# A change to a kernel

A Trainium2 kernel in raw Bass. Each change is traced through the code before it is run; then its result is given, and at the end why.

## The inputs

From the reference program:

~~~python
D_MODEL = 2048
BATCH = 1
SEQ = 256
DEPTH = 1
MIX_WIDTH = D_MODEL
HEAD_DIM = 128
DELTA_WIDTH = MIX_WIDTH // 2
N_DELTA_HEADS = DELTA_WIDTH // HEAD_DIM
DILATED_WIDTH = MIX_WIDTH - DELTA_WIDTH
N_DILATED_HEADS = DILATED_WIDTH // HEAD_DIM
DILATION_PAIRS = ((128, 1), (512, 4), (2048, 16))
N_BRANCH = 3
ATTN_BLOCK = 128
DELTA_CHUNK = 64
SHORT_CONV_WIDTH = 5
FFN_CONV_WIDTH = 3
D_FF = 5632
ROPE_THETA = 500000.0
ROT_DIM = HEAD_DIM // 4
NORM_EPS = 1e-6
NEG_INF = -1e30
PROJ_WIDTH = 4 * DELTA_WIDTH + 4 * N_DELTA_HEADS + 3 * N_BRANCH * DILATED_WIDTH
CTX_LEN = 256
GRID_W = 64
W_BRANCH = D_MODEL // 2
NA_HEADS = 16
NA_HEAD_DIM = W_BRANCH // NA_HEADS
NA_WIN_H = 8
NA_WIN_W = 16
POOL_WINDOWS = (2, 4, 8, 16)
POOL_GROUPS = len(POOL_WINDOWS)
POOL_GROUP_DIM = W_BRANCH // POOL_GROUPS
RWKV_HEAD_DIM = 64
RWKV_HEADS = W_BRANCH // RWKV_HEAD_DIM
RWKV_LORA = 64
RMS_EPS = 1e-6
LNX_EPS = 64e-5
NEG_INF_2 = -1e30
D_IN = int(sum(IN_SIZES))
def setup_inputs(seed=0):
    out = dict(first_inputs(seed))
    for name, value in second_inputs(seed + 1).items():
        if name != "x":
            out[name + "_2"] = value
    return out
def setup_inputs(seed=0):
    import zlib
    import numpy as np
    out = dict(_drawn_inputs(seed))
    spreads = {}
    factors = {'norm_mix_w': 3.861,
     'delta_norm_w': 6.03,
     'norm_ffn_w': 3.936,
     'norm_final_w': 2.72,
     'norm_g_2': 3.874,
     'b_mod_2': 3.989,
     'na_rpb_2': 200.0,
     'pool_scale_2': 17.894,
     'rw_w2_2': 8.0,
     'rw_k_k_2': 38.0,
     'rw_k_a_2': 4.713,
     'rw_lnx_g_2': 64.0,
     'rw_lnx_b_2': 200.0}
    for name, (base, spread) in spreads.items():
        noise = np.random.default_rng([zlib.crc32(name.encode()), seed]).standard_normal(out[name].shape)
        drawn = base * np.exp(spread * noise) if base else spread * noise
        out[name] = jnp.asarray(drawn.astype(out[name].dtype))
    for name, factor in factors.items():
        out[name] = (out[name] * factor).astype(out[name].dtype)
    return out
~~~

## The kernel

This version passes the check below. Parts that the changes do not touch are left out, as marked.

~~~python
import concourse.bass as bass
from concourse import mybir
import numpy as np
F32 = mybir.dt.float32
FR = mybir.dt.float32r
I32 = mybir.dt.int32
ACT = mybir.ActivationFunctionType
ALU = mybir.AluOpType
AX = mybir.AxisListType
P = 128
D = 2048
KT = D // P
T = 256
TT = T // P
HEADS = 8
# ... lines 16 to 20 left out
NBR = 3
# ... lines 22 to 48 left out
def at(p, add=0, div=1, mul=1):
# ... lines 50 to 52 left out
def constants():
# ... lines 54 to 57 left out
    c["ident"] = np.eye(P)
# ... lines 59 to 104 left out
def dilated_masks():
    q = np.arange(T)[:, None]
    k = np.arange(T)[None, :]
    out = np.zeros((P, TT, NBR, T), np.float32)
# ... lines 109 to 114 left out
def program(nc, a, out):
    base = -(-nc.sbuf_base // 64) * 64
    sems, mem = {}, {}
    def S(name):
        if name not in sems:
            sems[name] = nc.alloc_semaphore(name)
        return sems[name]
# ... lines 122 to 132 left out
    C = lambda name, j=0, n=P: consts[:, cc[name][0] + j * n:cc[name][0] + (j + 1) * n]
    C64 = lambda name, j=0: C(name, j, CHUNK)
# ... lines 135 to 177 left out
    b4 = lambda i: banks[i][:, :].rearrange("p (m c) -> p m c", m=4)
# ... lines 179 to 427 left out
    def start_sum(pe):
        pe.wait_ge(S("sq_added"), 1)
        nc.tensor.matmul(banks[0][:, 0:T], C("ones"), sq[:, 0, :], start=True, stop=True).then_inc(S("ss_ready"), 1)
    def gates_turn(pe):
        pe.wait_ge(S("gate_step"), 1)
        for t in range(TT):
            last = nc.tensor.transpose(banks[0][:, t * P:(t + 1) * P], qkv[:, 0, t * P:(t + 1) * P], C("ident"))
# ... lines 435 to 463 left out
    def delta_pe(pe, it, fill):
# ... lines 465 to 473 left out
        for b in range(4):
            last = nc.tensor.matmul(banks[b][:, :], C("ones"), sq[:, 2 * b:2 * b + 2, :], start=True, stop=True)
        last.then_inc(S("head_ss"), 1)
        pe.wait_ge(S("gcur_ready"), n1(1, 1))
        for t in range(TT):
            for d in range(2):
                g = gcur[:, t, d, :]
                for k, m in enumerate((C("upto", d), C("before", 1 - d), C("chunk", 0), C("chunk", 1))):
# ... lines 482 to 486 left out
        for j in range(4):
            for t in range(TT):
                nc.tensor.transpose(b4(t)[:, j, :], qkv[:, 8 + j, t * P:(t + 1) * P], C("ident"))
                last = nc.tensor.transpose(b4(2 + t)[:, j, :], qkv[:, 4 + j, t * P:(t + 1) * P], C("ident"))
# ... lines 491 to 494 left out
        for tau in range(2):
# ... lines 496 to 499 left out
            for d in range(2):
                ts = delta_tile(d, tau) * P
                for j in range(4):
                    nc.tensor.matmul(b4(d)[:, j, :], gcur[:, ts // P, d, j:j + 1].to_broadcast([P, P]),
                                     C("upto", d), start=True, stop=True)
# ... lines 505 to 513 left out
            for c in range(2):
# ... lines 515 to 520 left out
                for j in range(4):
                    for d in range(2):
                        ts = delta_tile(d, tau) * P + r0(d)
                        last = nc.tensor.matmul(b4(d)[own(d), j, :], qkv[:, 4 + j, ts:ts + CHUNK], state(tau, c)[:, d, j, :],
# ... lines 525 to 528 left out
                for j in range(4):
                    for d in range(2):
                        last = nc.tensor.matmul(b4(2 + d)[own(d), j, :], jX[own(d), 4 * d + j, :], Rr[own(d), d, j, :],
# ... lines 532 to 535 left out
                for j in range(4):
                    for d in range(2):
                        last = nc.tensor.matmul(b4(4 + d)[:, j, :], Kt[own(d), d, j, :], Vn[own(d), d, j, :],
# ... lines 539 to 543 left out
            for j in range(4):
                for c in range(2):
                    for d in range(2):
                        ts = part(c ^ d)
                        last = nc.tensor.matmul(b4(d)[:, j, ts], state(tau, c)[:, d, j, :], qdec[:, d, j, ts],
                                                start=j == 0 and c == 0, stop=False, skip_group_check=True)
            last.then_inc(S("o_part"), 1)
            for c in range(2):
                pe.wait_ge(S("o_part"), n2(c + 1, 2))
                for j in range(4):
                    for d in range(2):
                        ts = part(c ^ d)
                        last = nc.tensor.matmul(b4(d)[:, j, ts], Vn[ts, d, j, :], QKT[ts, 4 * d + j, :],
# ... lines 557 to 563 left out
        for b in range(2):
            last = nc.tensor.matmul(banks[b][:, :], C("ones"), sq[:, 2 * b:2 * b + 2, :], start=True, stop=True)
# ... lines 566 to 570 left out
    def delta_act(act, it, fill):
# ... lines 572 to 601 left out
        for t in range(TT):
            nc.scalar.copy(vtok[:, t], b4(t))
            last = nc.scalar.copy(ktok[:, t], b4(2 + t))
        last.then_inc(S("delta_ready"), 1)
        F(2)
        for tau in range(2):
            for d in range(2):
                act.wait_ge(S("pairs_ready"), at((tau * 2 + d + 1, it, 4)))
                nc.scalar.activation(qdec[:, d], b4(d), ACT.Exp).then_inc(S("edec_ready"), 1)
# ... lines 611 to 614 left out
            for c in range(2):
                F(1)
                for d in range(2):
# ... lines 618 to 623 left out
                    for j in range(4):
                        last = nc.scalar.activation(Vn[rows, d, j, :], b4(2 + d)[rows, j, :], ACT.Copy,
# ... lines 626 to 636 left out
    def delta_dve(dve, ch, it, fill):
# ... lines 638 to 712 left out
        for t in range(TT):
            nc.vector.tensor_tensor(shift[:, t], sums[:, 0, t].rearrange("p d (j c) -> p d j c", c=1).to_broadcast([P, 2, 4, CHUNK]),
                                    C("open").rearrange("p (d a c) -> p d a c", d=2, a=1).to_broadcast([P, 2, 4, CHUNK]),
# ... lines 716 to 719 left out
        for tau in range(2):
            for d in range(2):
                ti = delta_tile(d, tau)
                dve.wait_ge(S("edec_ready"), at((tau * 2 + d + 1, it, 4)))
                for c in range(2):
                    last = nc.vector.tensor_tensor(gam[part(c), 4 * d:4 * d + 4, :], b4(d)[part(c), :, part(c)],
# ... lines 726 to 737 left out
            for c in range(2):
                nxt = (1, 2, 0, 1)[2 * tau + c]
                for d in range(2):
# ... lines 741 to 744 left out
                    for j in range(4):
                        last = nc.vector.scalar_tensor_tensor(Rr[rows, d, j, :], b4(d)[rows, j, :],
# ... lines 747 to 750 left out
                for d in range(2):
# ... lines 752 to 754 left out
                    for j in range(4):
                        last = nc.vector.scalar_tensor_tensor(Sv[:, nxt, d, j, :], state(tau, c)[:, d, j, :],
                                                              esum[:, 2 + ck, ti, d, j:j + 1], b4(4 + d)[:, j, :],
# ... lines 758 to 763 left out
            for d in range(2):
# ... lines 765 to 767 left out
                if tau == 0:
                    nc.vector.tensor_copy(o, b4(d)).then_inc(S("o_read"), 1)
                else:
                    nc.vector.tensor_tensor(o, b4(d), o, ALU.add).then_inc(S("o_read"), 1)
# ... lines 772 to 793 left out
    mask3 = place("mask3", D0, [P, TT, NBR, T])
    QK = [place(f"QK{u}", D0 + 6 + 6 * u, [P, 2 * NBR, T]) for u in range(2)]
    VC = [place(f"VC{u}", D0 + 18 + 3 * u, [P, NBR, T]) for u in range(2)]
    VT = place("VT", D0 + 24, [P, NBR, TT, P])
    Sc = place("Sc", D0 + 27, [P, TT, NBR * T])
    PT = place("PT", D0 + 33, [P, NBR * TT, T])
    cosb = place("cosb", D0 + 39, [64, T])
    sinb = place("sinb", D0 + 40, [64, T])
    rot = place("rot", D0 + 72.5, [64, 2 * NBR, T])
# ... lines 803 to 858 left out
    qkv_d = nc.dram_tensor("qkv_d", [HEADS, P, 9, T], F32, kind="Internal").ap()
    MIX0 = (0, 18, 36, 72)
    MODS = {n: m for m, n in enumerate(list(range(0, 17)) + list(range(18, 35)) + list(range(36, 50)))}
    LAST = HEADS - 1
# ... lines 863 to 875 left out
    def mix_store(sp, n):
        if n < 9 * LAST:
            sp.wait_ge(S("ev_ready"), n + 1)
            sp.dma_start(qkv_d[n // 9, :, part_index(n), :], EV[n // 36][:, n % 4, :]).then_inc(S(f"ev_stored{n % 4}"), 16)
    def mix_pe(pe, seg):
        for n in range(MIX0[seg], MIX0[seg + 1]):
# ... lines 882 to 885 left out
            for q in range(4):
# ... lines 887 to 905 left out
                if q == 2 and n > MIX0[seg] and n - 1 in MODS:
                    pe.wait_ge(S("mod_copied"), MODS[n - 1] + 1)
                    nc.tensor.matmul(banks[7 - s][:, 384:386], modS[seg // 2][:, :], C("fold", 0, 2),
                                     start=True, stop=True).then_inc(S("mod_folded"), 1)
                yield
    def mix_evict(dve, n):
        p = mpanel(n)
        dve.wait_ge(S("panel_used"), at(p, 3))
        if n >= 9 * LAST:
            if n == 9 * LAST:
                dve.wait_ge(S("scored"), HEADS - 2)
                dve.wait_ge(S("v_turned"), HEADS - 2)
            i = part_index(n)
            dst = QK[LAST % 2][:, i, :] if i < 6 else VC[LAST % 2][:, i - 6, :]
        else:
            if n >= 4:
                dve.wait_ge(S(f"ev_stored{n % 4}"), 16 * (n // 4))
            dst = EV[n // 36][:, n % 4, :]
        nc.vector.tensor_tensor(dst, pbank(p), RS[n // 36][:, :], ALU.mult).then_inc(S("ev_ready"), 1)
    def mod_copy(act, n):
        act.wait_ge(S("ev_ready"), n + 1)
        act.wait_ge(S("mod_used"), MODS[n] + 1)
        nc.scalar.copy(modS[n // 36][:, :], banks[6 + mpanel(n)[0] % 2][:, T:T + P]).then_inc(S("mod_copied"), 1)
    def mix_free(act, n):
        act.wait_ge(S("ev_ready"), n + 1)
        act.sem_inc(S("proj_read"), 1)
    def mix_act(act, seg):
        for n in range(MIX0[seg], MIX0[seg + 1]):
            p = mpanel(n)
            s = (p[0] + 1) % 2
            for q in range(4):
                if n > MIX0[seg]:
                    if q == 1 and n - 1 in MODS:
                        mod_copy(act, n - 1)
                    if q == 1 and n - 1 not in MODS:
                        mix_free(act, n - 1)
                    if q == 3 and n - 1 in MODS:
                        act.wait_ge(S("mod_folded"), MODS[n - 1] + 1)
                        nc.scalar.copy(MOD[:, MODS[n - 1], :], banks[6 + s][:, 384:386]).then_inc(S("proj_read"), 1)
                    if q == 0:
                        act.wait_ge(S(f"panel_loaded{s}"), at(ahead(p, 1), 1, 2, 16))
                        act.wait_ge(S("panel_used"), at(p, 2))
                    c = slice(512 * q, 512 * q + 512)
                    nc.scalar.copy(w_hi[:, s, c], ring[:, s, c]).then_inc(S("panel_hi"), 1)
                yield
        mix_free(act, n)
        act_split(act, ahead(p))
    def mix_dve(dve, seg):
        for n in range(MIX0[seg], MIX0[seg + 1]):
            p = mpanel(n)
            s = (p[0] + 1) % 2
            for q in range(4):
                if n > MIX0[seg]:
                    if q == 0:
                        mix_evict(dve, n - 1)
                    dve.wait_ge(S("panel_hi"), at(p, 1, 1, 4) + q + 1)
                    c = slice(512 * q, 512 * q + 512)
                    last = nc.vector.tensor_tensor(w_lo[:, s, c], ring[:, s, c], w_hi[:, s, c].bitcast(F32), ALU.subtract)
                    if q == 3:
                        last.then_inc(S("panel_split"), 1)
                yield
        mix_evict(dve, n)
        dve_split(dve, ahead(p))
    def s_out(q, b):
        return banks[2 * q][:, b * T:(b + 1) * T] if b < 2 else banks[1][:, q * T:(q + 1) * T]
    PARTS = ((0, 8), (8, 14), (14, 16))
    mx_two = place("mx_two", D0 + 48.5, [P, 2, KT, T], FR)
    mx_hi, mx_lo = mx_two[:, 0], mx_two[:, 1]
    sqw = place("sqw", D0, [P, 2, T])
    sqw_sum = place("sqw_sum", D0 + 2, [P, T])
    def squares_sum(pe, total, two, nth):
        pe.wait_ge(S("sq_added"), 1 + (KT - 2) * nth)
        nc.tensor.matmul(banks[0][:, 0:T], C("ones"), total, start=True, stop=False)
        pe.wait_ge(S("sq_ready"), 4 + KT * nth)
        nc.tensor.matmul(banks[0][:, 0:T], C("ones"), two[:, (KT - 1) % 2, :], start=False, stop=True).then_inc(S("ss_ready"), 1)
    def square_act(act, k, total, two, nth):
        if k >= 3:
            act.wait_ge(S("sq_added"), 1 + (KT - 2) * nth + k - 2)
        nc.scalar.activation(two[:, k % 2, :] if k else total, x[:, k, :], ACT.Square).then_inc(S("sq_ready"), 1)
    def square_add(dve, k, total, two, nth):
        if 1 <= k <= KT - 2:
            dve.wait_ge(S("sq_ready"), 4 + KT * nth + k + 1)
            if k > 1:
                dve.wait_ge(S("sq_added"), 1 + (KT - 2) * nth + k - 1)
            nc.vector.tensor_tensor(total, total, two[:, k % 2, :], ALU.add).then_inc(S("sq_added"), 1)
    def wout_tiles(pe, k0, k1):
        for j in range(2):
            p = (first["wout"] + j, None, 0)
            s = p[0] % 2
            if k0 == 0:
                pe.wait_ge(S("panel_split"), at(p, 3))
                pe.wait_ge(S("proj_read"), at(p, 1))
            for k in range(k0, k1):
                hi, lo = w_hi[:, s, k * P:(k + 1) * P], w_lo[:, s, k * P:(k + 1) * P]
                last = wide_tile(wide(p), hi, lo, mx_two[:, :, k, :], k == 0, k == KT - 1)
            if k1 == KT:
# ... lines 1002 to 1007 stand in the diff
                for _ in fill:
                    pass
                pe.wait_ge(S("proj_read"), at(mpanel(71), 3))
            else:
                pe.wait_ge(S(f"dil_loaded{u}"), 32 * (h // 2 + 1))
# ... lines 1013 to 1018 stand in the diff
                pe.wait_ge(S("pt_ready"), 2 * h)
            for q in range(TT):
                for b in range(NBR):
# ... lines 1022 to 1034 stand in the diff
            F(10)
            for q in range(TT):
                pe.wait_ge(S("p_ready"), 2 * h + q + 1)
                for m in range(2 * NBR):
                    o = b4(2 * q)[:, m, :] if m < 4 else b4(1)[:, 2 * q + m - 4, :]
                    last = nc.tensor.transpose(o, Sc[:, q, m * P:(m + 1) * P], C("ident"))
            last.then_inc(S("p_turned"), 1)
            F(4)
            pe.wait_ge(S("pt_ready"), 2 * h + 2)
            pe.wait_ge(S("vtok_ready"), h + 1)
            if h:
                pe.wait_ge(S("dil_out"), h)
            for m in range(2 * NBR):
                last = nc.tensor.matmul(banks[3][:, 0:T], VT[:, m // 2, m % 2, :], PT[:, m, :],
                                        start=m == 0, stop=m == 2 * NBR - 1)
            last.then_inc(S("dil_mixed"), 1)
            F(2)
        pe.wait_ge(S("whole_ready"), 3)
        wout_tiles(pe, 14, KT)
    def whole_act(act, i):
        k = slice(*PARTS[i])
        nc.scalar.copy(mx_hi[:, k, :], mixed[:, k, :]).then_inc(S("whole_hi"), 1)
    def whole_dve(dve, i):
        k = slice(*PARTS[i])
        dve.wait_ge(S("whole_hi"), i + 1)
        nc.vector.tensor_tensor(mx_lo[:, k, :], mixed[:, k, :], mx_hi[:, k, :].bitcast(F32),
                                ALU.subtract).then_inc(S("whole_ready"), 1)
    def dil_act(act, fill):
        F = filler(fill)
        def swap(h, half):
            if half == 0 and h:
                act.wait_ge(S("roped"), h)
            if half == 0 and h < LAST:
                act.wait_ge(S(f"dil_loaded{h % 2}"), 32 * (h // 2 + 1))
            r = slice(32 * half, 32 * half + 32)
            q = slice(32 - 32 * half, 64 - 32 * half)
            nc.scalar.copy(rot[r, :, :], QK[h % 2][q, :, :]).then_inc(S("qk_swapped"), 1)
        swap(0, 0)
        swap(0, 1)
        for h in range(HEADS):
            if h == LAST:
                for _ in fill:
                    pass
                act.wait_ge(S("ev_ready"), 9 * HEADS)
                swap(h, 0)
                swap(h, 1)
                act.wait_ge(S("dil_out"), LAST - 1)
                whole_act(act, 1)
            F(4)
            act.wait_ge(S("v_turned"), h + 1)
            if h:
                act.wait_ge(S("dil_mixed"), h)
            nc.scalar.copy(VT[:, 0:2].rearrange("p b t c -> p (b t) c"), b4(4))
            nc.scalar.copy(VT[:, 2], b4(5)[:, 0:2, :]).then_inc(S("vtok_ready"), 1)
            F(3)
            if h + 2 < LAST:
                swap(h + 1, 0)
            F(1)
            for q in range(TT):
                act.wait_ge(S("max_ready"), 2 * h + q + 1)
                nc.scalar.activation(Sc[:, q, :], Sc[:, q, :], ACT.Exp, bias=amax[:, q:q + 1],
                                     accum_out=asum[:, q:q + 1]).then_inc(S("exp_ready"), 1)
                F(2)
            if h + 2 < LAST:
                swap(h + 1, 1)
            F(2)
            act.wait_ge(S("p_turned"), h + 1)
            for q in range(TT):
                nc.scalar.copy(PT[:, 0:4, q * P:(q + 1) * P], b4(2 * q))
                nc.scalar.copy(PT[:, 4:6, q * P:(q + 1) * P], b4(1)[:, 2 * q:2 * q + 2, :]).then_inc(S("pt_ready"), 1)
            if h + 2 == LAST:
                swap(h + 1, 0)
                swap(h + 1, 1)
                F(6)
            else:
                F(6)
            if h == 3:
                whole_act(act, 0)
        act.wait_ge(S("dil_out"), HEADS)
        whole_act(act, 2)
    def dil_dve(dve, ch, fill):
        F = filler(fill)
        dve.wait_ge(S("angles"), 4)
        nc.vector.tensor_copy(cosb[:, :], cos0[:, :])
        nc.vector.tensor_copy(RS[1][:, :], RS[0][:, :])
        ch(nc.vector.tensor_scalar(sinb[:, :], sin0[:, :], one("sign")[0:64, :], None, ALU.mult))
        three = lambda ap: ap.rearrange("p (a t) -> p a t", a=1).to_broadcast([64, NBR, T])
        def rope(h, F):
            for b in (0, NBR):
                qk, ro = QK[h % 2][0:64, b:b + NBR, :], rot[:, b:b + NBR, :]
                if b == 0:
                    dve.wait_ge(S("qk_swapped"), 2 * h + 2)
                nc.vector.tensor_tensor(qk, qk, three(cosb[:, :]), ALU.mult)
                F(1)
                ch(nc.vector.tensor_tensor(ro, ro, three(sinb[:, :]), ALU.mult))
                F(1)
                last = nc.vector.tensor_tensor(qk, qk, ro, ALU.add)
                if b == 0:
                    F(1)
            last.then_inc(S("roped"), 1)
            F(1)
        still = lambda n: None
        rope(0, still)
        for h in range(HEADS):
            u = h % 2
            if h == LAST:
# ... lines 1141 to 1146 stand in the diff
            dve.wait_ge(S("scored"), h + 1)
            for q in range(TT):
                mk = mask3[:, q].rearrange("p b t -> p (b t)")
                nc.vector.scalar_tensor_tensor(Sc[:, q, 0:512], banks[2 * q][:, :], QSCALE, mk[:, 0:512],
                                               ALU.mult, ALU.add)
                ch(nc.vector.scalar_tensor_tensor(Sc[:, q, 512:768], s_out(q, 2), QSCALE,
                                                  mk[:, 512:768], ALU.mult, ALU.add))
                m = amax[:, q:q + 1]
# ... lines 1155 to 1162 stand in the diff
                ch(nc.vector.reciprocal(r, asum[:, q:q + 1]))
                nc.vector.tensor_scalar(Sc[:, q, :], Sc[:, q, :], r, None, ALU.mult).then_inc(S("p_ready"), 1)
                F(2)
            if h + 2 < LAST:
                rope(h + 1, F)
            elif h + 1 < LAST:
                F(4)
                rope(h + 1, still)
                F(2)
            else:
                F(6)
            if h == 3:
                whole_dve(dve, 0)
            dve.wait_ge(S("dil_mixed"), h + 1)
            nc.vector.tensor_copy(mixed[:, HEADS + h, :], banks[3][:, 0:T]).then_inc(S("dil_out"), 1)
            F(2)
        whole_dve(dve, 2)
    def dil_pool(pool):
        pool.wait_ge(S("delta_done"), 3)
        pool.dma_start(mask3[:, :, :, :], a["mask3"]).then_inc(S("side_loaded"), 16)
        for h in range(LAST):
            u = h % 2
            for r in range(4):
                pool.wait_ge(S(f"ev_stored{r}"), 16 * ((9 * h + 8 - r) // 4 + 1))
            if h >= 2:
                pool.wait_ge(S("scored"), h - 1)
                pool.wait_ge(S("v_turned"), h - 1)
            pool.dma_start(QK[u][:, :, :], qkv_d[h, :, 0:6, :]).then_inc(S(f"dil_loaded{u}"), 16)
            pool.dma_start(VC[u][:, :, :], qkv_d[h, :, 6:9, :]).then_inc(S(f"dil_loaded{u}"), 16)
    def add_pe(pe):
        for k in range(2, KT):
            p = (first["wout"] + k, None, 0)
            project_wide(pe, p, mx_two)
        squares_sum(pe, sqw_sum[:, :], sqw, 1)
    def add_act(act):
        for k in range(KT):
            p = (first["wout"] + k, None, 0)
            act.wait_ge(S("proj_read"), at(p, 3))
            split_act(act, k, g_ffn)
            tick(act, act_split, p)
            square_act(act, k, sqw_sum[:, :], sqw, 0)
        root_act(act, 2, RS[2][:, :])
    def add_dve(dve, ch):
        for k in range(KT):
            p = (first["wout"] + k, None, 0)
            square_add(dve, k - 1, sqw_sum[:, :], sqw, 0)
            dve.wait_ge(S("panel_used"), at(p, 3))
            ch(nc.vector.tensor_tensor(x[:, k, :], wide(p)[:, 0, :], x[:, k, :], ALU.add))
            nc.vector.tensor_tensor(x[:, k, :], wide(p)[:, 1, :], x[:, k, :], ALU.add).then_inc(S("proj_read"), 1)
            split_dve(dve, KT + k + 1, k, g_ffn)
            tick(dve, dve_split, p)
        root_dve(dve, ch, 2, RS[2][:, :])
    h_two = place("h_two", W0 + 16, [P, 2, FT, T], FR)
    h_hi, h_lo = h_two[:, 0], h_two[:, 1]
    fraw = place("fraw", W0 + 104, [P, 2, 2, T + 2])
    fcv = place("fcv", W0 + 108.25, [P, 2, 2, T])
    fpart = place("fpart", W0 + 112.25, [P, T])
    def up_pe(pe):
        for k in range(2 * FT):
            p = (first["up"] + k, None, 0)
            project_wide(pe, p, x_two)
    def up_act(act):
        def high(i):
            act.wait_ge(S("up_prod"), i + 1)
            nc.scalar.copy(h_hi[:, i, :], fcv[:, i % 2, 0, :]).then_inc(S("up_hi"), 1)
        for i in range(FT):
            for g in range(2):
                p = (first["up"] + 2 * i + g, None, 0)
                act.wait_ge(S("panel_used"), at(p, 3))
                if i or g:
                    act.wait_ge(S("proj_read"), at(p, 2))
                nc.scalar.copy(fpart[:, :], wide(p)[:, 1, :]).then_inc(S("up_part"), 1)
                tick(act, act_split, p)
                if g == 1 and i:
                    high(i - 1)
                if g == 0:
                    act.wait_ge(S("up_conv"), 2 * i + 1)
                    nc.scalar.activation(fcv[:, i % 2, 0, :], fcv[:, i % 2, 0, :], ACT.Silu).then_inc(S("up_silu"), 1)
        high(FT - 1)
    def up_dve(dve, ch):
# ... lines 1243 to 1297 left out
    def down_sum(pe):
        pe.wait_ge(S("down_added"), KT - 2)
        for b in range(2):
            nc.tensor.matmul(banks[b][:, 0:T], C("ones"), sqd_sum[:, b, :], start=True, stop=False)
        pe.wait_ge(S("sq_down"), KT)
        for b in range(2):
            last = nc.tensor.matmul(banks[b][:, 0:T], C("ones"), sqd[:, b, :], start=False, stop=True)
# ... lines 1305 to 1311 left out
    def ctx_sum(pe, j):
        pe.wait_ge(S("ctx_folded"), j + 1)
        nc.tensor.matmul(banks[2][:, 0:T], C("ones"), sqc[:, 0, :], start=j == 0, stop=j == 3).then_inc(S("ctx_sum"), 1)
# ... lines 1315 to 1356 left out
    def down_act(act):
# ... lines 1358 to 1372 left out
        nc.scalar.activation(scratch, C("ones")[:, 0:1], ACT.Sqrt)
# ... lines 1374 to 1450 left out
    def na_v_rows(pe, i):
# ... lines 1452 to 1455 left out
        for t in range(4):
            last = nc.tensor.transpose(b4(4)[:, t, :], NAV[u][:, t * P:(t + 1) * P], C("ident"))
# ... lines 1458 to 1468 left out
    def na_turn_p(pe, i):
        for h in range(2):
            for q in range(TT):
                pe.wait_ge(S("np_ready"), 4 * i + 2 * h + q + 1)
                for m in range(4):
                    last = nc.tensor.transpose(b4(2 * h + q)[:, m, :], NSc[:, h, q, m * P:(m + 1) * P], C("ident"))
# ... lines 1475 to 1534 left out
    def na_copy_p(act, i):
        for h in range(2):
            for q in range(TT):
                act.wait_ge(S("np_turned"), 4 * i + 2 * h + q + 1)
                nc.scalar.copy(NPT[:, h, :, q * P:(q + 1) * P], b4(2 * h + q)).then_inc(S("npt_ready"), 1)
    def na_act(act):
        for i in range(WT):
            u = i % 2
            for j in range(4):
                p, kind = na_panel(i, j), na_kind(i, j)
                if kind == 3:
                    nc.scalar.activation(scratch, C("ones")[:, 0:1], ACT.Silu)
# ... lines 1547 to 1560 left out
            nc.scalar.copy(NVT[u][:, :, :], b4(4)).then_inc(S("nvt_ready"), 1)
# ... lines 1562 to 1626 left out
    def pool_turn(pe, g):
        pe.wait_ge(S("proj_read"), at((first["pool"] + 4 * g + 1, None, 0), 3))
        for c in range(2):
            for t in range(TT):
                last = nc.tensor.transpose(banks[0][:, t * T + c * P:t * T + (c + 1) * P], PU[:, c, t * P:(t + 1) * P], C("ident"))
# ... lines 1632 to 1670 left out
    def pool_act(act):
        for n in range(16):
# ... lines 1673 to 1686 left out
            if n == 1:
                nc.scalar.activation(scratch, C("ones")[:, 0:1], ACT.Silu)
# ... lines 1689 to 1758 left out
    def kk_sum(pe, kt):
# ... lines 1760 to 1762 left out
        nc.tensor.matmul(banks[0][:, :], C("pairs"), SQb[:, :], start=True, stop=True).then_inc(S("kk_summed"), 1)
    def v_turn(pe, kt):
        u = kt % 2
        pe.wait_ge(S("v_mirrored"), kt + 1)
        for b in range(4):
            nc.tensor.transpose(b4(2)[:, b, :], KS[u][:, 4, b * P:(b + 1) * P], C("ident"))
            last = nc.tensor.transpose(b4(3)[:, b, :], Vr[:, b * P:(b + 1) * P], C("ident"))
# ... lines 1770 to 1787 left out
    def v_copy(act, kt):
        u = kt % 2
        act.wait_ge(S("v_turned2"), kt + 1)
        nc.scalar.copy(VS[u][:, 0:4, :], b4(2))
        nc.scalar.copy(VS[u][:, 4:8, :], b4(3)).then_inc(S("kv_ready"), 1)
# ... lines 1793 to 1870 left out
    for it_ in range(4):
        FILL += [("r", it_, j) for j in range(2)]
        for half in range(2):
            op = 2 * it_ + half
            for b in range(NBR):
# ... lines 1876 to 1966 left out
        last = nc.vector.tensor_tensor(w_lo[:, s, c], ring[:, s, c], w_hi[:, s, c].bitcast(F32), ALU.subtract)
# ... lines 1968 to 2064 left out
    def rw_pe(pe, fill):
        F = lambda: next(fill, None)
        def wa(g):
            it_ = g // 4
            pe.wait_ge(S("wa_loaded"), 16 * (it_ + 1))
            for d in range(2):
                src_ = (LW, LWr)[d]
                n0 = ((256, 384, 0, 128)[g % 4], 128 * (g % 4))[d]
                for j in range(2):
                    for r, b in ((slice(0, 64), 0), (slice(64, 128), 1)):
                        last = nc.tensor.matmul(b4(b)[:, 2 * d + j, :], WA[r, d, j, :], src_[r, n0:n0 + P],
# ... lines 2076 to 2078 left out
        def means(it_):
            pe.wait_ge(S("rw_dve"), vv("yacc", 4 * it_ + 3))
            for j in range(2):
                last = nc.tensor.matmul(banks[2][:, j * T:(j + 1) * T], C("pairs"), Y_[:, j, :], start=True, stop=True)
            last.then_inc(S("rw_mm"), 1)
            mm.here("mean", it_)
        def variances(it_):
            pe.wait_ge(S("rw_act"), aa("sq", it_))
            for j in range(2):
                last = nc.tensor.matmul(banks[3][:, j * T:(j + 1) * T], C("pairs"), SQy[:, j, :], start=True, stop=True)
# ... lines 2089 to 2112 left out
        for g in range(NG):
# ... lines 2114 to 2189 left out
            for l in range(3):
# ... lines 2191 to 2201 left out
                if tau == 3 and l == 0:
                    pe.wait_ge(S("rw_dve"), vv("ar", g))
                    for j in range(2):
                        last = nc.tensor.matmul(banks[2][:, j * T:(j + 1) * T], C("pairs"), KDs[:, j, :], start=True, stop=True)
# ... lines 2206 to 2284 left out
    def rw_act(act, fill):
        F = lambda: next(fill, None)
        def sigmoids(g, k):
# ... lines 2288 to 2290 left out
            for m in range(4):
                d, j = divmod(m, 2)
                col = (2 * it_ + j) * 2 + d
                last = nc.scalar.activation((LdE, AaK)[k][:, m, :], b4(k)[:, m, :], ACT.Sigmoid,
# ... lines 2295 to 2397 left out
    def rw_dve(dve, ch, fill):
        F = lambda: next(fill, None)
        def cumulate(g):
            dve.wait_ge(S("rw_act"), aa("sigw", g))
            Tm, Lc = TmA[g % 2], LcE[g % 2]
            for m in range(4):
                last = nc.vector.tensor_tensor_scan(Lc[:, m, :], C("carry"), LdE[:, m, :], 0.0, ALU.mult, ALU.add)
# ... lines 2405 to 2754 left out
    def last_act(act):
# ... lines 2756 to 2762 left out
        nc.scalar.activation(s2(476, 1), C("ones")[:, 0:1], ACT.Sqrt)
# ... lines 2764 to 2930 left out
def host_arrays(i):
# ... lines 2932 to 2942 left out
    q = w[:, 4 * W + 32:].reshape(D, 3, NBR * HEADS, P).copy()
    order = np.concatenate([np.arange(16), np.arange(32, 48), np.arange(16, 32), np.arange(48, P)])
    q[:, 0:2] = q[:, 0:2][..., order]
    q = panels(q.reshape(D, -1)).reshape(3, NBR, HEADS, P, D)
    o["w_dil"] = q.transpose(2, 1, 0, 3, 4).reshape(HEADS * 9, P, D)
# ... lines 2948 to 2976 left out
    o["w_logit"] = w[10 * WT + 1:].reshape(NBR, KT // 2, 2, P, D).transpose(1, 0, 2, 3, 4).reshape(-1, P, D)
    q = np.stack([panels(i["w_branch_2"][0, b]) for b in range(NBR)], 0).reshape(NBR, KT // 2, 2, P, WT * P)
# ... lines 2979 to 3008 left out
~~~

## The check

Each version is built for the chip and then run in the instruction-level simulator with its race detector on. The run must end, and the outputs must be finite and agree with the reference within bounds. A version can fail by a data race, a semaphore race, a deadlock, NaN or inf, wrong values, a read of memory that it has not written, or a refusal by the build. The simulator fills memory that was never written with NaN and refuses most reads of bytes that still belong to an earlier tile. The race detector takes semaphore waits and drains, with what follows from them, as order. Queue order serves between TensorE's matmuls and transposes, except in the row-tile case below; on another engine it does not order a compute instruction's write after an earlier compute instruction's read, whatever the distance. It also counts as data races, when nothing orders them, two engines on one PSUM bank and 32-partition quadrant, reads included; two matmuls from different row tiles of one tiling mode into one bank and quadrant; and two Pool instructions in which different Q7 cores both read or both write the same 16 partitions, the cores being counted from each operand's start partition. A wait on an engine's compute instruction covers its earlier compute instructions. Most reads of SBUF or PSUM bytes last written under another tensor's name are refused, padding included.

## Change 1, to the kernel above

~~~diff
--- before.py
+++ after.py
@@ -1002,6 +1002,15 @@
                 last.then_inc(S("panel_used"), 1)
     def dil_pe(pe, fill):
         F = filler(fill)
+        def turn_values(h):
+            u = h % 2
+            if h:
+                pe.wait_ge(S("vtok_ready"), h)
+            for b in range(NBR):
+                for t in range(TT):
+                    m = 2 * b + t
+                    last = nc.tensor.transpose(b4(4 + m // 4)[:, m % 4, :], VC[u][:, b, t * P:(t + 1) * P], C("ident"))
+            last.then_inc(S("v_turned"), 1)
         for h in range(HEADS):
             u = h % 2
             if h == LAST:
@@ -1013,6 +1022,7 @@
             if h == LAST:
                 pe.wait_ge(S("whole_ready"), 1)
                 wout_tiles(pe, 0, 8)
+                turn_values(h)
             F(4)
             pe.wait_ge(S("roped"), h + 1)
             if h:
@@ -1022,13 +1032,8 @@
                     last = nc.tensor.matmul(s_out(q, b), QK[u][:, 2 * b, q * P:(q + 1) * P], QK[u][:, 2 * b + 1, :],
                                             start=True, stop=True)
             last.then_inc(S("scored"), 1)
-            if h:
-                pe.wait_ge(S("vtok_ready"), h)
-            for b in range(NBR):
-                for t in range(TT):
-                    m = 2 * b + t
-                    last = nc.tensor.transpose(b4(4 + m // 4)[:, m % 4, :], VC[u][:, b, t * P:(t + 1) * P], C("ident"))
-            last.then_inc(S("v_turned"), 1)
+            if h < LAST:
+                turn_values(h)
             if h == LAST:
                 pe.wait_ge(S("whole_ready"), 2)
                 wout_tiles(pe, 8, 14)
@@ -1141,6 +1146,8 @@
                 for _ in fill:
                     pass
                 rope(h, still)
+                dve.wait_ge(S("roped"), HEADS)
+                whole_dve(dve, 1)
             F(4)
             if h == 0:
                 dve.wait_ge(S("side_loaded"), 48)
@@ -1155,8 +1162,6 @@
                 ch(nc.vector.reduce_max(m, Sc[:, q, :], AX.X))
                 nc.vector.tensor_scalar(m, m, -1.0, None, ALU.mult).then_inc(S("max_ready"), 1)
                 F(2)
-            if h == LAST:
-                whole_dve(dve, 1)
             for q in range(TT):
                 dve.wait_ge(S("exp_ready"), 2 * h + q + 1)
                 r = arec[:, q:q + 1]
~~~

### Trace

1. Hunks in order.
   - `turn_values(h)` is a new helper in `dil_pe`: it waits `vtok_ready` h, makes six transposes of `VC[u]` into banks 4 and 5, and increments `v_turned`.
   - At h = 7 it is called after `wout_tiles(pe, 0, 8)`, before `F(4)` and the `roped` wait.
   - The inline block is removed; h < 7 calls the helper in the old place.
   - `dil_dve` at h = 7 gains a wait on `roped` 8 and `whole_dve(dve, 1)` right after `rope(h, still)`.
   - The later `whole_dve(dve, 1)`, between the max and reciprocal loops, is removed.

2. Trips h = 0, 3, 6. At h = 0 there is no `vtok_ready` wait; at h = 3 it is 3, at h = 6 it is 6. Transposes m = 0..5 go to `b4(4)[:, 0..3]` and `b4(5)[:, 0..1]`, after `scored`, as before. `F` is not used inside the helper, so the fill order is unchanged.

3. Trip h = 7: is `VC[1]` written before the earlier transposes? The old block stood behind `roped` 8, which covered the DVE evictions. Now that wait comes later. Panels 63..71 go directly to `QK[1]` and `VC[1]` in `mix_evict`, each incrementing `ev_ready`. Panel 71 is not in `MODS` (which ends at 49), so `mix_free(act, 71)` waits `ev_ready` 72 and then increments `proj_read`. PE waits `proj_read` at `at(mpanel(71), 3)` before all of this.

4. Does offset 3 mean that panel 71 itself has been read? The body of `at` is left out, but `add_act` waits `proj_read` at `at(p, 3)` before using the `x[:, k]` that `add_dve` finishes with p's own increment, and `wout_tiles` uses offset 1 for reuse of a two-slot bank. Offset 3 therefore includes p. The chain DVE eviction 71, `ev_ready` 72, ACT, `proj_read`, PE covers all of `VC[1]`.

5. Are banks 4 and 5 free at h = 7? `pe.wait_ge(S("vtok_ready"), 7)` covers ACT's copies for h = 6, since the increment is on the second copy. Scores use banks 0, 2 and 1, turned probabilities the same, the mix bank 3. ACT may now copy banks 4 and 5 while PE scores: different banks, no collision. The `wout` tiles surrounded these transposes before as well; `wide` is not shown, but its tiles 8..13 already ran beside ACT's copy of banks 4 and 5 with nothing between.

6. ACT's early `VT` write: after `v_turned` 8 it waits `dil_mixed` 7, so PE's last reads of `VT` for h = 6 are complete. Holds.

7. The moved `whole_dve(1)` writes `mx_lo[:, 8:14]`. `mx_two` starts at D0+48.5 and each half is 16 KiB, so `mx_lo` starts at D0+64.5 and columns 8..13 occupy D0+72.5 to D0+78.5. `rot` is at D0+72.5 with 6*256*4 bytes = 6 KiB: exactly the same bytes on partitions 0..63. Could the write overtake rope's read of `rot`? VectorE queue order would not close that. `dve.wait_ge(S("roped"), HEADS)` does: the eighth increment is on the last `tensor_tensor(qk, qk, ro, ALU.add)`, and the wait covers the earlier b = 0 add too.

8. Is `rot` read or written afterwards? ACT's swaps for h = 7 are the last, and DVE waited `qk_swapped` 16 before its multiply. No later rope exists. Any other live buffer in those 6 KiB would already collide with `rot`, which was live until this point.

9. Inputs of `whole_dve(1)`: `whole_hi` 2 comes from `whole_act(act, 1)`, issued after `dil_out` 6, so `mixed[:, 8:14]` (heads 0..5) and `mx_hi` are complete. DVE's wait orders it behind its own copies too. PE at that time reads `mx_two` columns 0..7 only; columns 8..13 are read after `whole_ready` 2.

10. Circular wait? DVE at h = 7 needs `qk_swapped` 16 and `whole_hi` 2. ACT produces both after its fill, `ev_ready` 72, `roped` 7 and `dil_out` 6, all from earlier trips. ACT then needs `v_turned` 8, which PE gives after `whole_ready` 1 (from h = 3), the `wout` waits and `vtok_ready` 7. PE then needs `roped` 8 and `pt_ready` 14; DVE has `roped` 8 before its new waits. DVE then takes `scored` 8. No cycle.

11. Semaphore counts: `v_turned` still reaches 8 and `whole_ready` 3, each from one engine in order. The `v_turned` 6 wait in `mix_evict` concerns h = 5 and is unaffected. The removed `whole_hi` wait protected only its own subtraction; the reciprocal loop has `exp_ready`.

12. Forecast: no fault found. The riskiest access is the early `mx_lo[:, 8:14]` write over `rot`, closed by `dve.wait_ge(S("roped"), HEADS)`; next is the early `VC[1]` read, closed by the `proj_read` wait for panel 71. The version is expected to pass.

Verdict before the run: it passes the check (chance of passing: 92 in 100).

### Result

The version passed the check. It also gave the right result on a Trainium2 chip.

## Why change 1 passed

A near version failed with a data race:

~~~text
RaceCondition: Single-core race (core 0)
WRITE(mx_two_107) without proper synchronization with prior op READ(rot_92) which is DVE instruction #1019, but this WRITE is only synchronized with DVE instructions through #1018.
Prior Instruction I-37106 : DVE TensorTensor wait:S[dve_chain]>=222 out=[dt.float32@QK1_84_set+768:[[1536, 64], [1, 768]]] in=[dt.float32@QK1_84_set+768:[[1536, 64], [1, 768]], dt.float32@rot_92_set+768:[[1536, 64], [1, 768]]] op=AluOpType.add  update:S[roped]++1
[cut]
~~~

From that version to this one:

~~~diff
--- before.py
+++ after.py
@@ -1147,4 +1147,5 @@
                     pass
                 rope(h, still)
+                dve.wait_ge(S("roped"), HEADS)
                 whole_dve(dve, 1)
             F(4)
~~~

The moved `whole_dve(dve, 1)` writes `mx_lo[:, 8:14]`. `mx_two` starts at D0+48.5 and each half is 16 KiB, so columns 8 to 13 fill D0+72.5 to D0+78.5. Those are the bytes of `rot` on partitions 0 to 63. The last `rope` reads `rot` just before.

`dve.wait_ge(S("roped"), HEADS)` orders the two. The eighth increment sits on the second add, a compute instruction, and a wait on it covers the engine's earlier compute instructions.

The near version lacks only that line. Its message names WRITE(mx_two_107) against READ(rot_92), an add on QK1 that carries `S[roped]++1`: the second add of `rope(7, still)`. The write was ordered only through DVE #1018, one instruction short.

In the kernel before the change, the write came after `dve.wait_ge(S("scored"), h + 1)`. PE gives that count after waiting `roped` 8.

The deciding rule comes from the stated check, and the message bears it out: queue order on VectorE does not order a write after an earlier read. The near version on a chip is not run.

The early transposes of `VC[1]` rest on PE's `proj_read` wait for panel 71, fed by `ev_ready` 72 through `mix_free`; banks 4 and 5 rest on `vtok_ready` 7.

The trace in hindsight. Step 7 decided it: it found the exact overlap with `rot` and named the `roped` wait, and the near version's message confirms that pair. Step 10 is false where it says "all from earlier trips": `ev_ready` 72 is waited for inside trip 7, and the DVE drains its `fill` in that same trip, before `rope`; the absence of a cycle stands, because that drain precedes the new waits. Step 8's "would already collide" is a guess for partitions 64 to 127, which `rot` does not occupy. Step 4 inferred the left-out `at` from its other uses, and step 5 could not see `wide`. The pass settles these doubts for the checker, and the right result was seen on the chip.

To carry over. When a VectorE write is moved earlier, compute the byte ranges of differently named buffers and check that a semaphore wait covers the last read of the shared bytes, even when that read is on VectorE itself.
